# A change to a kernel

A Trainium2 kernel in raw Bass. Each change is traced through the code before it is run; then its result is given, and at the end why.

## The inputs

From the reference program:

~~~python
D_MODEL = 1024
BATCH = 1
SEQ = 256
DEPTH = 2
CHUNK = 64
HEAD_DIM = 64
N_MIXERS = 4
GROUP_WIDTH = D_MODEL // N_MIXERS
D_MIX = N_MIXERS * GROUP_WIDTH
SWA_HEADS = GROUP_WIDTH // HEAD_DIM
SWA_KV_HEADS = SWA_HEADS // 2
SWA_WINDOW = 128
SWA_WIN_CHUNKS = -(-SWA_WINDOW // CHUNK)
DSA_HEADS = GROUP_WIDTH // HEAD_DIM
DSA_Q_RANK = D_MODEL // 8
IDX_HEADS = 4
IDX_DIM = 32
DSA_TOPK = 256
DSA_QBLOCK = 128
MLSTM_HEADS = GROUP_WIDTH // HEAD_DIM
MLSTM_CONV = 4
S5_GROUP_CH = 16
S5_GROUPS = GROUP_WIDTH // S5_GROUP_CH
S5_STATE = 64
D_FF = 2816
N_SUB = 3
ALPHA = (2 * DEPTH) ** 0.25
BETA = (8 * DEPTH) ** -0.25
LN_EPS = 1e-5
NEG_INF = -1e30
N_SOFTMAX_HEADS = SWA_HEADS + DSA_HEADS
D_IN = sum(IN_SIZES)
kernel_name = "hybrid_chunk_causal_parallel_heads"
~~~

The reference program's inputs, by name, type and shape:

~~~text
x: float32 [1, 256, 1024]
c: float32 [1, 1024]
ada_w: float32 [2, 1024, 9216]
ada_b: float32 [2, 9216]
ln_g: float32 [2, 3, 1024]
ln_b: float32 [2, 3, 1024]
ffn_w13: float32 [2, 2, 1024, 5632]
ffn_w2: float32 [2, 2, 2816, 1024]
w_in: float32 [2, 1024, 2092]
w_out: float32 [2, 1024, 1024]
sinks: float32 [2, 4]
w_uq: float32 [2, 128, 256]
w_iq: float32 [2, 128, 128]
conv_w: float32 [2, 4, 512]
conv_b: float32 [2, 512]
ig_b: float32 [2, 4]
fg_b: float32 [2, 4]
mh_norm_g: float32 [2, 256]
lam_re: float32 [2, 16, 64]
lam_im: float32 [2, 16, 64]
log_step: float32 [2, 16]
b_re: float32 [2, 16, 64, 16]
b_im: float32 [2, 16, 64, 16]
c_re: float32 [2, 16, 16, 64]
c_im: float32 [2, 16, 16, 64]
d_skip: float32 [2, 256]
glu_w: float32 [2, 256, 256]
glu_b: float32 [2, 256]
~~~

## The kernel

This version passes the check below. Parts that the changes do not touch are left out, as marked.

~~~python
from contextlib import ExitStack
import concourse.bass as bass
from concourse import mybir
F32 = mybir.dt.float32
F32R = mybir.dt.float32r
BF16 = mybir.dt.bfloat16
ALU = mybir.AluOpType
ACT = mybir.ActivationFunctionType
AX = mybir.AxisListType.X
P = 128
D = 1024
KT = D // P
T = 256
DEPTH = 2
D_FF = 2816
CW = 256
CHUNKS = D_FF // CW
MIX_CHUNKS = 6
GPL = 2 * CHUNKS + MIX_CHUNKS
G_MIX = CHUNKS
G_FFN2 = CHUNKS + MIX_CHUNKS
HD = 64
H = 4
N_SUB = 3
ALPHA = (2 * DEPTH) ** 0.25
LN_EPS = 1e-5
NEG = -1e30
TAKEN = -3e38
TOPK = 64
IDX_SCALE = (32 * 4) ** -0.5
SLOPES = [2.0 ** -(i + 1) for i in range(8)]
SLOPES_A, SLOPES_B = SLOPES[0::2], SLOPES[1::2]
MAGIC = 1.5 * 2.0 ** 23
INV_2PI = 0.15915494309189535
TWO_PI_1, TWO_PI_2, TWO_PI_3 = 6.28125, 1.9350051879882812e-3, 3.0198289163009303e-07
PI_BELOW = 3.1415925
GELU_C, GELU_S = 0.044715, 0.7978845608028654
C_QA, C_KA, C_VA, C_CQ, C_KB, C_VB, C_KI, C_WI, C_QK, C_VC, C_IG, C_FG, C_OC, C_UD = (
    0, 256, 384, 512, 640, 704, 768, 800, 804, 1316, 1572, 1576, 1580, 1836)
MIX_PIECES = [
    [(0, C_UD, 256), (256, C_KI, 32), (288, C_KI, 32), (320, C_KI, 32), (352, C_KI, 32), (384, C_CQ, 128)],
    [(0, C_VB, 64), (64, C_VA, 128), (192, C_WI, 4), (196, C_KB, 64), (260, C_KB, 64), (324, C_IG, 4), (328, C_FG, 4)],
    [(0, C_QK, 512)],
    [(0, C_QA, 256), (256, C_KA, 64), (320, C_KA, 64), (384, C_KA + 64, 64), (448, C_KA + 64, 64)],
    [(0, C_VC, 256)],
    [(0, C_OC, 256)],
]
OUT_TILES = [[6, 7], [2, 3], [0], [1], [4], [5]]
LOADS = [2] * CHUNKS + [len(p) for p in MIX_PIECES] + [2] * CHUNKS
LOADS_PER_LAYER = [sum(LOADS[s::2]) for s in range(2)]
R_LNG, R_LNB, R_CW, R_CB, R_MHG, R_DS, R_GB, R_LR, R_LI, ROWS = 0, 24, 48, 64, 68, 70, 72, 74, 82, 90
PARAM_DMAS = 24
AW = 512
BLOCKS = 9 * D // AW
FIRST = 2 * D // AW
ADA = {(0, 0): dict(zip(range(10), range(0, 10))), (0, 1): dict(zip(range(10), range(12, 22))),
       (1, 0): dict(zip((0, 1, 2, 3, 4, 7, 8, 9), range(22, 30))), (1, 1): dict(zip((0, 1), (30, 31)))}
ADA_MIX = {0: (10, 11), 1: ()}
TURN_ORDER = [0, 1, 4, 5, 2, 3, 6, 7]
HT = T // 2
TABLE_STEPS = (1, 2, 4, 8, 16, 32, 64)
ROT_STEPS = 6 * len(TABLE_STEPS)
NZ = 24
def trunk(nc, x, c, ada_w, ada_b, ln_g, ln_b, ffn_w13, ffn_w2, w_in, w_out, sinks, w_uq, w_iq,
          conv_w, conv_b, ig_b, fg_b, mh_norm_g, lam_re, lam_im, log_step, b_re, b_im, c_re, c_im,
          d_skip, glu_w, glu_b, out):
    ctx = ExitStack()
    with ctx:
        def sb(name, shape, dt=F32):
            offset[name] = (nc.sbuf_base + 31) // 32 * 32
            return ctx.enter_context(nc.sbuf_tensor(name, shape, dt))
        def over(name, of, shape, skip=0):
            return nc.alloc_sbuf_tensor_at(name, shape, F32R, offset=offset[of] + 4 * skip)
        sems, offset = {}, {}
        def sem(name):
            if name not in sems:
                sems[name] = ctx.enter_context(nc.semaphore(name))
            return sems[name]
        w_in_ring = [sb(f"w_in_ring{s}", [P, KT, 512]) for s in range(2)]
        w_out_ring = [sb(f"w_out_ring{s}", [P, 2, D]) for s in range(2)]
        arena = sb("arena", [P, 6144])
        ada_w_sb = arena[:, 0:8 * AW].rearrange("p (t n) -> p t n", n=AW)
        h_ring = arena[:, 4608:5632].rearrange("p (s n) -> p s n", n=T)
        silu_ring = arena[:, 5632:6144].rearrange("p (s n) -> p s n", n=T)
# ... lines 85 to 89 left out
        uT = sb("uT", [P, KT, T])
# ... lines 91 to 114 left out
        mod_a = sb("mod_a", [P, N_SUB, 8])
        mod_b = sb("mod_b", [P, N_SUB, 8])
# ... lines 117 to 135 left out
        uT_lo = sb("uT_lo", [P, KT, T])
# ... lines 137 to 149 left out
        u_hi, u_lo = over("u_hi", "uT", [P, KT, T]), over("u_lo", "uT_lo", [P, KT, T])
# ... lines 151 to 163 left out
        PS = ctx.enter_context(nc.psum_tensor("PS", [P, 8, 512], F32))
# ... lines 165 to 169 left out
        def heads(ap):
            return ap.rearrange("p (t h) -> p t h", t=2)
        def col(r, k=0):
            return prm[:, r + k:r + k + 1]
        block = ctx.enter_context(nc.Block())
        def settle(eng):
            eng.wait_ge(sem("const_step"), 1)
        def waited(eng):
            eng.sem_inc(sem("waits_passed"), 1)
        def w_in_tile(ring, slot, ft):
            return ring[slot][:, :, :].rearrange("p k (h f c) -> p k h f c", h=2, f=2)[:, :, :, ft, :]
        def ff_tile(l, f, c):
            return l * 44 + 22 * f + 2 * c
        def ff_group(f, c):
            return (0, G_FFN2)[f] + c
        def in_loads(l, g):
            return 16 * (l * LOADS_PER_LAYER[g % 2] + sum(LOADS[g % 2:g + 1:2]))
        def ring_use(l, g):
            return l * (GPL // 2) + g // 2
        def ada_at(n):
            return divmod(FIRST + n, BLOCKS)
        def mod_of(n):
            return 4 * ada_at(n)[1]
        @block.sync
        def _(sp):
            sp.dma_start(c_sb[:, :], c.rearrange("o (p t) -> p (o t)", t=8)).then_inc(sem("c_loaded"), 16)
            def load_ada(dst, n, loaded):
                if n:
                    sp.wait_ge(sem("acc_step"), n * 8)
                l, block = ada_at(n)
                sp.dma_start(dst[:, :, :], ada_w[l, :, block * AW:(block + 1) * AW].rearrange("(p t) n -> p t n", t=8)
                             ).then_inc(sem(loaded), 16)
            def load_ada_first(t):
                sp.dma_start(ada_first[t], ada_w[0].rearrange("(p t) n -> p t n", t=8)[:, t, 0:2 * D]
                             ).then_inc(sem(f"ada_first_loaded{t}"), 16)
# ... lines 205 to 211 left out
            def load_ffn_in(l, f, slot, column, use):
                sp.wait_ge(sem(f"w_in_used{slot}"), use + 1)
                waited(sp)
                for half, off in ((0, 0), (1, D_FF)):
                    cols = slice(column + off, column + off + CW)
                    sp.dma_start(w_in_ring[slot][:, :, half * CW:(half + 1) * CW],
                                 ffn_w13[l:l + 1, f, :, cols].rearrange("o (t p) n -> p (o t) n", p=P)
                                 ).then_inc(sem(f"w_in_loaded{slot}"), 16)
            def load_ffn_out(l, f, slot, column, use):
                sp.wait_ge(sem(f"w_out_used{slot}"), use + 1)
                waited(sp)
                sp.dma_start(w_out_ring[slot][:, :, :],
                             ffn_w2[l:l + 1, f, column:column + CW, :].rearrange("o (t p) n -> p (o t) n", p=P)
                             ).then_inc(sem(f"w_out_loaded{slot}"), 16)
            def load_ln(l, s):
                for k, src in enumerate((ln_g, ln_b)):
                    sp.dma_start(ln_bc[:, k, :], src[l:l + 1, s, :].to_broadcast([P, D])
                                 ).then_inc(sem("ln_bc_loaded"), 16)
            for l in range(DEPTH):
                L = slice(l, l + 1)
# ... lines 232 to 245 left out
                for r, src in ((R_LR, lam_re), (R_LI, lam_im)):
                    sp.dma_start(prow[r:r + 8, :], src[L].rearrange("o (i two) p -> (o i) (two p)", two=2)).then_inc(pl, 16)
                for half in range(2):
                    sp.dma_start(log_dt[64 * half:64 * half + 64, :],
                                 log_step[L].rearrange("o (i two) -> two (o i)", two=2)[half:half + 1].to_broadcast([64, 8]),
                                 allow_slow_non_contiguous=True).then_inc(pl, 16)
                for k, src in enumerate((b_re, b_im)):
                    sp.dma_start(b_raw[:, k, :, :], src[L].rearrange("o (i two) p c -> (two p) (o i) c", two=2)).then_inc(pl, 16)
                for k, src in enumerate((c_re, c_im)):
                    for rep in range(2):
# ... lines 256 to 264 left out
                def load_beside(f, c):
                    if c + 1 < CHUNKS:
                        g = ff_group(f, c + 1)
                        if l == 0 and f == 0 and c == 0:
                            sp.wait_ge(sem("ada_first_step"), 6)
                        load_ffn_in(l, f, g % 2, (c + 1) * CW, ring_use(l, g))
                        load_ffn_out(l, f, g % 2, (c + 1) * CW, ring_use(l, g))
                    if c in ADA[l, f]:
                        load_ada(ada_w_sb, ADA[l, f][c], "ada_loaded")
# ... lines 274 to 278 left out
                def load_mix_in(m):
                    g = G_MIX + m
                    slot = g % 2
                    sp.wait_ge(sem(f"w_in_used{slot}"), ring_use(l, g) + 1)
                    waited(sp)
                    for dst, src, w in MIX_PIECES[m]:
                        sp.dma_start(w_in_ring[slot][:, :, dst:dst + w],
                                     w_in[L, :, src:src + w].rearrange("o (t p) n -> p (o t) n", p=P)
                                     ).then_inc(sem(f"w_in_loaded{slot}"), 16)
                def load_mix_out(m):
                    g = G_MIX + m
                    slot = g % 2
                    sp.wait_ge(sem(f"w_out_used{slot}"), ring_use(l, g if m < 4 else g - 2) + 1)
                    waited(sp)
                    t0, tn = OUT_TILES[m][0], len(OUT_TILES[m])
                    at = 1 if m >= 4 else 0
                    sp.dma_start(w_out_ring[slot][:, at:at + tn, :],
                                 w_out[L, t0 * P:(t0 + tn) * P, :].rearrange("o (t p) n -> p (o t) n", p=P)
                                 ).then_inc(sem(f"w_out_loaded{slot}"), 16)
# ... lines 298 to 329 left out
        def _(pe):
# ... lines 331 to 341 left out
            def turn(src, l, s):
                for tt in range(2):
                    if s is not None:
                        pe.wait_ge(sem("xn_act"), l * 6 + (2 * s + tt + 1))
                        if tt == 1:
                            pe.wait_ge(sem("xn_dve"), l * 3 + (s + 1))
                    for j in TURN_ORDER:
                        mm = pe.transpose(PS[:, 4 + j // 2, (j % 2) * T + tt * P:(j % 2) * T + (tt + 1) * P],
                                          src[:, tt, j * P:(j + 1) * P], ident[:, :])
                        if tt == 1:
                            mm.then_inc(sem("x_turned"), 1)
            def spread_gate(n, hf):
                pe.wait_ge(sem("diag_ready"), n * 2 + (hf + 1))
                if hf == 1:
                    pe.wait_ge(sem("gate_ready"), n * 2 + hf)
                pe.matmul(PS[:, 7, :], ones[:, :], diag, start=True, stop=True).then_inc(sem("gate_spread"), 1)
            def seed_y():
                for b in range(4):
                    pe.matmul(PS[:, b, :], zeros_bf[0:1, 0:P], zeros_bf[0:1, :], start=True, stop=False)
            def ada_sum(n, out, acc=acc):
                pe.wait_ge(sem("acc_step"), n * 8 + 8)
                for a in range(AW // P):
                    mm = pe.matmul(out[:, a:a + 1], acc[:, a * P:(a + 1) * P], ones[:, 0:1], start=True, stop=True)
                mm.then_inc(sem("ada_summed"), 1)
            def ffn_chunk(l, f, c):
                slot = ff_group(f, c) % 2
                tile = ff_tile(l, f, c)
                first, last = c == 0, c == CHUNKS - 1
                for ft in range(2):
                    pe.wait_ge(sem("w_in_split"), tile + (ft + 1))
                    pe.wait_ge(sem("h_done"), tile + (ft + 1))
                    lo = w_in_tile(w_in_lo, slot, ft)
                    for half in range(2):
                        for i, kt in enumerate(TURN_ORDER):
                            if first and ft == 0 and half == 0 and i % 2 == 0:
                                pe.wait_ge(sem("uT_split"), l * 8 + (4 * f + i // 2 + 1))
                            hi = w_in_hi[ft][:, kt, half, :]
                            y = PS[:, 4 + ft, half * T:(half + 1) * T]
                            pe.matmul(y, hi, u_hi[:, kt, :], start=(i == 0), stop=False)
                            pe.matmul(y, hi, u_lo[:, kt, :], start=False, stop=False)
                            mm = pe.matmul(y, lo[:, kt, half, :], u_hi[:, kt, :], start=False, stop=(i == KT - 1))
                    mm.then_inc(sem("ag_ready"), 1)
                if first and l == 0 and f == 0:
                    pe.wait_ge(sem("consts_ready"), 7)
                    pe.wait_ge(sem("mod_step"), 4)
                    pe.wait_ge(sem("y_read"), 4)
                    seed_y()
                if c - 1 in ADA[l, f]:
                    n = ADA[l, f][c - 1]
                    if c == 7 and l == 0:
                        pe.wait_ge(sem("mod_ready"), (1, 4)[f])
                    at = 4 * (n - ADA[l, f][0])
                    ada_sum(n, PS[:, 6, at:at + 4])
                for k, (tt, ft) in enumerate(((0, 0), (0, 1), (1, 0), (1, 1)) if last else ((0, 0), (1, 0), (0, 1), (1, 1))):
                    if tt == 0:
                        pe.wait_ge(sem("w_out_split"), tile + (ft + 1))
                        pe.wait_ge(sem("h_done"), tile + (ft + 3))
                    for hf in range(2):
                        tok, cols = slice(tt * P, (tt + 1) * P), slice(hf * 512, (hf + 1) * 512)
                        h_hi, h_lo = h_parts[:, 2 + ft, tok], h_parts[:, ft, tok]
                        y = PS[:, 2 * tt + hf, :]
# ... lines 403 to 411 left out
            def release_out(slot):
                pe.drain().then_inc(sem(f"w_out_used{slot}"), 1)
# ... lines 414 to 422 left out
            for l in range(DEPTH):
# ... lines 424 to 452 left out
                turn(xn, l, 0)
                pe.wait_ge(sem("uT_act"), l * 12 + 8)
                pe.wait_ge(sem("uT_dve"), l * 12 + 8)
                pe.wait_ge(sem("y_read"), l * 12 + 8)
                def z_out(n):
                    if n == 3:
                        pe.wait_ge(sem("gate_ready"), l * 6 + 4)
                    if n >= 4:
                        pe.wait_ge(sem("z_read"), l * NZ + (n - 3))
                    return PS[:, 4 + n % 4, 0:T]
                def z_feature(n, slot, c0, m=P):
                    o = z_out(n)
                    for kt in range(KT):
                        mm = pe.matmul(o[0:m, :], w_in_ring[slot][:, kt, c0:c0 + m], uT[:, kt, :],
                                       start=(kt == 0), stop=(kt == KT - 1))
                    mm.then_inc(sem("z_ready"), 1)
                def z_token(n, slot, c0, w, tt):
                    o = z_out(n)
                    for kt in range(KT):
                        mm = pe.matmul(o[:, 0:w], uT[:, kt, tt * P:(tt + 1) * P], w_in_ring[slot][:, kt, c0:c0 + w],
                                       start=(kt == 0), stop=(kt == KT - 1))
                    mm.then_inc(sem("z_ready"), 1)
                def chunk_in(m):
                    g = G_MIX + m
                    pe.wait_ge(sem(f"w_in_loaded{g % 2}"), in_loads(l, g))
                def chunk_done(m):
                    pe.drain().then_inc(sem(f"w_in_used{(G_MIX + m) % 2}"), 1)
                def s5_inputs(b):
                    if b >= 2:
                        pe.wait_ge(sem("bu_read"), l * 4 + (b - 1))
                    for k in range(2):
                        i = 2 * b + k
                        q, t = i % 4, i // 4
                        for ri in range(2):
                            mm = pe.matmul(PS[:, 2 * (b % 2) + k, ri * T:(ri + 1) * T],
                                           bbT[32 * q:32 * q + 32, ri, t, :], udT[32 * q:32 * q + 32, t, :],
                                           start=True, stop=True)
                    mm.then_inc(sem("bu_ready"), 1)
                def scores(q_of, k_of, rows_of, signal):
                    for h in range(H):
                        r = rows_of(h)
                        for tt, w in ((0, P), (1, T)):
                            mm = pe.matmul(PS[:, h, (0, P)[tt]:(0, P)[tt] + w], q_of(h)[r, tt * P:(tt + 1) * P],
                                           k_of(h)[r, 0:w], start=True, stop=True)
                    mm.then_inc(sem(signal), 1)
                def half(h):
                    return slice(64 * (h % 2), 64 * (h % 2) + 64)
                chunk_in(0)
# ... lines 501 to 549 left out
                def turn_probs(src, signal):
                    for b, c0 in enumerate((0, P, 2 * P)):
                        for h in range(H):
                            mm = pe.transpose(PS[:, 4 + b, h * P:(h + 1) * P], src[:, h, c0:c0 + P], ident[:, :])
                        mm.then_inc(sem(signal), 1)
                def mix_values(pt, v_of, bank):
                    for h in range(H):
                        o = PS[half(h), bank, (h // 2) * T:(h // 2 + 1) * T]
                        ptv = pt[:, :, :].rearrange("p h n -> p (h n)")
                        mm = pe.matmul(o[:, 0:P], v_of(0, h), ptv[:, h * P:(h + 1) * P], start=True, stop=True)
                        for kt in range(2):
                            mm = pe.matmul(o[:, P:T], v_of(kt, h), ptv[:, 512 * (kt + 1) + h * P:512 * (kt + 1) + (h + 1) * P],
                                           start=(kt == 0), stop=(kt == 1))
                    return mm
# ... lines 564 to 572 left out
                pe.wait_ge(sem("ptb_ready"), l * 3 + 3)
                mix_values(work[1], lambda kt, h: tokv[:, kt, 0:64], 4).then_inc(sem("ob_ready"), 1)
                pe.wait_ge(sem("pa_ready"), l * 2 + 2)
                pe.wait_ge(sem("ob_read"), l + 1)
# ... lines 577 to 598 left out
                def y_chunk(m):
                    g = G_MIX + m
                    pe.wait_ge(sem(f"w_out_loaded{g % 2}"), ring_use(l, g if m < 2 else g + 2) * 16 + 16)
                    for k, kt in enumerate(OUT_TILES[m]):
                        for b in range(4):
                            tt, hf = b // 2, b % 2
                            pe.matmul(PS[:, b, :], oT[:, kt, tt * P:(tt + 1) * P],
                                      w_out_ring[g % 2][:, k, hf * 512:(hf + 1) * 512], start=False, stop=False)
                    pe.drain().then_inc(sem(f"w_out_used{g % 2}"), 1)
# ... lines 608 to 664 left out
        def _(v):
# ... lines 666 to 681 left out
            def ada_first_step(t):
                v.wait_ge(sem(f"ada_first_loaded{t}"), 16)
                if t == 0:
                    v.tensor_scalar(acc_w, ada_first[t], cs[:, t:t + 1], None, ALU.mult).then_inc(sem("ada_first_step"), 1)
                else:
                    v.wait_ge(sem("ada_first_step"), t)
                    v.scalar_tensor_tensor(acc_w, ada_first[t], cs[:, t:t + 1], acc_w, ALU.mult, ALU.add
                                           ).then_inc(sem("ada_first_step"), 1)
            def first_mods():
                v.wait_ge(sem("consts_ready"), 7)
                kts = lambda ap, g: ap.rearrange("p (h i) -> p h i", h=2)[:, :, 2 * g:2 * g + 2]
                for g in range(2):
                    v.wait_ge(sem("first_summed"), g + 1)
                    v.scalar_tensor_tensor(kts(mod_a[:, 0, :], g), kts(PS[:, 3 - g, 8:16], g), 1.0, kts(abT[:, 8:16], g),
                                           ALU.add, ALU.add).then_inc(sem("mod_step"), 1)
                    v.tensor_tensor(kts(mod_b[:, 0, :], g), kts(PS[:, 3 - g, 0:8], g), kts(abT[:, 0:8], g), ALU.add
                                    ).then_inc(sem("mod_step"), 1)
            def ada_block(n, buf, loaded, count, acc=acc, summed=None):
                v.wait_ge(sem(loaded), count * 16)
                if summed:
                    v.wait_ge(sem("ada_summed"), summed)
                for t in range(8):
                    if t == 0:
                        v.tensor_scalar(acc[:, :], buf[:, t, :], cs[:, t:t + 1], None, ALU.mult).then_inc(sem("acc_step"), 1)
                    else:
                        v.wait_ge(sem("acc_step"), n * 8 + t)
                        v.scalar_tensor_tensor(acc[:, :], buf[:, t, :], cs[:, t:t + 1], acc[:, :], ALU.mult, ALU.add
                                               ).then_inc(sem("acc_step"), 1)
            def mod_cols(n, count, bank, at):
                v.wait_ge(sem("ada_summed"), n + count)
                l, block = ada_at(n)
                bias = l * 72 + 4 * block
                w = 4 * count
                k = mod_of(n)
                v.tensor_tensor(mod[:, k:k + w], PS[:, bank, at:at + w], abT[:, bias:bias + w], ALU.add
                                ).then_inc(sem("mod_ready"), 1)
            def mod_ab(s, lng, n, mods):
                v.wait_ge(sem("mod_ready"), mods)
                sh, scl = mod[:, 24 * s:24 * s + 8], mod[:, 24 * s + 8:24 * s + 16]
                g, b = prm[:, R_LNG + 8 * lng:R_LNG + 8 * lng + 8], prm[:, R_LNB + 8 * lng:R_LNB + 8 * lng + 8]
                v.scalar_tensor_tensor(mod_a[:, s, :], scl, 1.0, g, ALU.add, ALU.mult).then_inc(sem("mod_step"), 1)
                v.wait_ge(sem("mod_step"), n * 3 + 1)
                v.scalar_tensor_tensor(t8, scl, 1.0, b, ALU.add, ALU.mult).then_inc(sem("mod_step"), 1)
                v.wait_ge(sem("mod_step"), n * 3 + 3)
                v.tensor_tensor(mod_b[:, s, :], t8, sh, ALU.add).then_inc(sem("mod_step"), 1)
            def u_low(k, split):
                two = slice(2 * k, 2 * k + 2)
                if k < 2:
                    v.wait_ge(sem("uT_high_act"), split * 2 + (k + 1))
                else:
                    v.wait_ge(sem("uT_high_dve"), split * 2 + (k - 1))
                v.tensor_tensor(u_lo[:, two, :], uT_lo[:, two, :], u_hi[:, two, :].bitcast(F32), ALU.subtract
                                ).then_inc(sem("uT_split"), 1)
            def evac_uT(s, turned, ab, split=None):
                dst = uT if split is None else uT_lo
                v.wait_ge(sem("mod_step"), ab * 3 + 1)
                for j in range(4, KT):
                    if j == 6 and split is not None:
                        v.wait_ge(sem("uT_dve"), turned // 2 + 2)
                        v.tensor_copy(u_hi[:, 4:6, :], uT_lo[:, 4:6, :]).then_inc(sem("uT_high_dve"), 1)
                        for k in (0, 2):
                            u_low(k, split)
                    if j % 2 == 0:
                        v.wait_ge(sem("x_turned"), turned + (TURN_ORDER.index(j + 1) + 1))
                    v.tensor_scalar(dst[:, j, :], PS[:, 4 + j // 2, (j % 2) * T:(j % 2 + 1) * T], mod_a[:, s, j:j + 1], mod_b[:, s, j:j + 1],
                                    ALU.mult, ALU.add).then_inc(sem("uT_dve"), 1)
                if split is None:
                    return
                v.wait_ge(sem("uT_dve"), turned // 2 + 4)
                v.tensor_copy(u_hi[:, 6:8, :], uT_lo[:, 6:8, :]).then_inc(sem("uT_high_dve"), 1)
                for k in (1, 3):
                    u_low(k, split)
            def gate_diag(s, n, mods, hf):
                v.wait_ge(sem("mod_ready"), mods)
                if hf:
                    v.wait_ge(sem("gate_spread"), n * 2 + 1)
                k = 24 * s + 16 + 4 * hf
                v.tensor_tensor(diag.rearrange("p (a b) -> p a b", a=4), ident[:, :].unsqueeze(1).to_broadcast([P, 4, P]),
                                mod[:, k:k + 4].unsqueeze(2).to_broadcast([P, 4, P]), ALU.mult
                                ).then_inc(sem("diag_ready"), 1)
            def ffn_tile(ft, tile):
                v.wait_ge(sem("silu_ready"), tile + (ft + 1))
                v.tensor_tensor(h_ring[:, ft, :], silu_ring[:, ft, :], PS[:, 4 + ft, T:2 * T], ALU.mult
                                ).then_inc(sem("h_step"), 1)
                v.wait_ge(sem("h_step"), tile * 2 + (2 * ft + 1))
                v.tensor_copy(h_parts[:, 2 + ft, :], h_ring[:, ft, :]).then_inc(sem("h_step"), 1)
                v.wait_ge(sem("h_step"), tile * 2 + (2 * ft + 2))
                v.tensor_tensor(h_parts[:, ft, :], h_ring[:, ft, :], h_parts[:, 2 + ft, :].bitcast(F32), ALU.subtract
                                ).then_inc(sem("h_done"), 1)
            def w_in_low(slot, ft, tile):
                v.wait_ge(sem("w_in_high"), tile + 1)
                v.tensor_tensor(w_in_tile(w_in_lo, slot, ft), w_in_tile(w_in_ring, slot, ft), w_in_hi[ft][:, :, :, :].bitcast(F32),
                                ALU.subtract).then_inc(sem("w_in_split"), 1)
            def w_out_low(slot, ft, tile):
                v.wait_ge(sem("w_out_high"), tile + 1)
                v.tensor_tensor(w_out_lo[slot][:, ft, :], w_out_ring[slot][:, ft, :], w_out_hi[ft][:, :].bitcast(F32), ALU.subtract
                                ).then_inc(sem("w_out_split"), 1)
            def ffn_chunk(l, f, c):
                slot = ff_group(f, c) % 2
                tile = ff_tile(l, f, c)
                for ft in range(2):
                    w_out_low(slot, ft, tile + ft)
                for ft in range(2):
                    ffn_tile(ft, tile)
                    if c != CHUNKS - 1:
                        w_in_low(1 - slot, ft, tile + (2 + ft))
                if c in ADA[l, f]:
                    n = ADA[l, f][c]
                    ada_block(n, ada_w_sb, "ada_loaded", n + 1 if n < 11 else n, summed=n)
            def deepnorm(l, s):
# ... lines 792 to 794 left out
                def neg_mean(tt):
                    v.wait_ge(sem("rstd_ready"), n * 2 + (tt + 1))
                    v.tensor_scalar(nmr[:, tt:tt + 1], mv[:, tt, 0:1], rstd[:, tt:tt + 1], -1.0, ALU.mult, ALU.mult
                                    ).then_inc(sem("nmr_ready"), 1)
                for tt in range(2):
# ... lines 800 to 818 left out
                    v.wait_ge(sem("mv_ready"), n * 2 + (tt + 1))
                    v.tensor_scalar(var_eps[:, tt:tt + 1], mv[:, tt, 1:2], LN_EPS, None, ALU.add).then_inc(sem("var_ready"), 1)
                neg_mean(1)
                v.wait_ge(sem("nmr_ready"), n * 2 + 2)
                v.tensor_scalar(xn[:, 1, 0:512], xn[:, 1, 0:512], rstd[:, 1:2], nmr[:, 1:2], ALU.mult, ALU.add
                                ).then_inc(sem("xn_dve"), 1)
            def residual(l, s, k):
                n, tt = l * 3 + s, k // 2
                if k % 2 == 0:
                    v.wait_ge(sem("ln_bc_loaded"), (n + 1) * 32)
                    v.wait_ge(sem("xn_act"), n * 2 + (tt + 1))
                    if tt == 1:
                        v.wait_ge(sem("xn_dve"), n + 1)
                    v.tensor_tensor(x_sb[:, tt, :], xn[:, tt, :], ln_bc[:, 0, :], ALU.mult).then_inc(sem("x_step"), 1)
                else:
                    v.wait_ge(sem("x_step"), n * 2 + (tt + 1))
                    v.tensor_tensor(x_sb[:, tt, :], x_sb[:, tt, :], ln_bc[:, 1, :], ALU.add).then_inc(sem("x_ready"), 1)
# ... lines 836 to 848 left out
            for l in range(DEPTH):
                step = [0]
                STEPS = 27
                def s5(ins):
                    ins.then_inc(sem("s5_step"), 1)
                    step[0] += 1
                    v.wait_ge(sem("s5_step"), l * STEPS + step[0])
                lr, li = prm[:, R_LR:R_LR + 8], prm[:, R_LI:R_LI + 8]
                def s5_angles():
                    v.wait_ge(sem("prm_ready"), l + 1)
                    v.wait_ge(sem("dt_ready"), l + 1)
                    v.tensor_tensor(S5["lrdt"], lr, S5["dt"], ALU.mult).then_inc(sem("lrdt_ready"), 1)
                    s5(v.tensor_tensor(S5["th"], li, S5["dt"], ALU.mult))
                    s5(v.tensor_scalar(S5["n"], S5["th"], INV_2PI, MAGIC, ALU.mult, ALU.add))
                    s5(v.tensor_scalar(S5["n"], S5["n"], MAGIC, None, ALU.subtract))
                    s5(v.scalar_tensor_tensor(S5["r"], S5["n"], -TWO_PI_1, S5["th"], ALU.mult, ALU.add))
                    s5(v.scalar_tensor_tensor(S5["r"], S5["n"], -TWO_PI_2, S5["r"], ALU.mult, ALU.add))
                    s5(v.scalar_tensor_tensor(S5["r"], S5["n"], -TWO_PI_3, S5["r"], ALU.mult, ALU.add))
                    v.tensor_scalar(S5["r0"], S5["r"], PI_BELOW, -PI_BELOW, ALU.min, ALU.max).then_inc(sem("angle_ready"), 1)
                def s5_poles():
                    v.wait_ge(sem("sin_ready"), l + 1)
                    s5(v.tensor_tensor(S5["sh2"], S5["sinh"], S5["sinh"], ALU.mult))
                    s5(v.tensor_scalar(S5["cos"], S5["sh2"], -2.0, 1.0, ALU.mult, ALU.add))
                    v.tensor_copy(cos_t[:, :, 1:2], S5["cos"].unsqueeze(2)).then_inc(sem("rot_start"), 1)
                    v.tensor_copy(sin_t[:, :, 1:2], S5["sin"].unsqueeze(2)).then_inc(sem("rot_start"), 1)
                    s5(v.tensor_tensor(S5["a_re"], S5["rho"], S5["cos"], ALU.mult))
                    s5(v.tensor_tensor(S5["a_im"], S5["rho"], S5["sin"], ALU.mult))
                    s5(v.tensor_scalar(S5["am1"], S5["a_re"], 1.0, None, ALU.subtract))
                def s5_inverse():
                    s5(v.tensor_tensor(S5["t1"], lr, lr, ALU.mult))
                    s5(v.tensor_tensor(S5["t2"], li, li, ALU.mult))
                    s5(v.tensor_tensor(S5["den"], S5["t1"], S5["t2"], ALU.add))
                    s5(v.reciprocal(S5["rden"], S5["den"]))
                    s5(v.tensor_tensor(S5["k1"], S5["am1"], lr, ALU.mult))
                    s5(v.tensor_tensor(S5["k2"], S5["a_im"], li, ALU.mult))
                def s5_gains():
                    s5(v.tensor_tensor(S5["k1"], S5["k1"], S5["k2"], ALU.add))
                    s5(v.tensor_tensor(S5["k_re"], S5["k1"], S5["rden"], ALU.mult))
                    s5(v.tensor_tensor(S5["k3"], S5["a_im"], lr, ALU.mult))
                    s5(v.tensor_tensor(S5["k4"], S5["am1"], li, ALU.mult))
                    s5(v.tensor_tensor(S5["k3"], S5["k3"], S5["k4"], ALU.subtract))
                    s5(v.tensor_tensor(S5["k_im"], S5["k3"], S5["rden"], ALU.mult))
                def table_ops(k, ops):
# ... lines 892 to 898 left out
                    for op in ops:
# ... lines 900 to 904 left out
                        elif op == 4:
                            v.wait_ge(sem("rot_step"), at + 4)
                            v.tensor_tensor(cos_t[:, :, hi], t4[0], t4[1], ALU.subtract).then_inc(sem("rot_step"), 1)
                        else:
                            v.wait_ge(sem("rot_step"), at + 4)
                            v.tensor_tensor(sin_t[:, :, hi], t4[2], t4[3], ALU.add).then_inc(sem("rot_step"), 1)
                TABLE_AT = {4: ((0, range(6)), (1, range(6))), 5: ((2, range(6)), (3, range(6))), 6: ((4, range(6)),),
# ... lines 912 to 969 left out
                def tiles2(ap):
                    return ap.rearrange("p (a b) -> p a b", a=2)
                def halves(ap):
                    return ap.rearrange("p a (h n) -> p a h n", h=2)
                def turns(table, tl):
                    return table[:, tl, 0:HT].unsqueeze(2).to_broadcast([P, 2, 2, HT])
# ... lines 976 to 988 left out
                def s5_scan(b, hf):
                    if hf:
                        v.wait_ge(sem("carry_step"), l * 6 + 6)
                    else:
                        v.wait_ge(sem("rotated_in"), l * 8 + 2 * (b + 1))
                    cols = slice(hf * HT, (hf + 1) * HT)
                    for i in (2 * b, 2 * b + 1):
                        for st, first in ((st_re, S5["k1"]), (st_im, S5["k2"])):
                            ins = v.tensor_tensor_scan(st[:, i, cols], S5["rho"][:, i:i + 1].to_broadcast([P, HT]), st[:, i, cols],
                                                       first[:, i:i + 1] if hf else 0.0, ALU.mult, ALU.add)
                    ins.then_inc(sem("scanned"), 1)
                def s5_carry():
                    v.wait_ge(sem("scanned"), l * 8 + 4)
                    e_re, e_im = st_re[:, :, HT - 1], st_im[:, :, HT - 1]
                    co, si = cos_t[:, :, HT], sin_t[:, :, HT]
                    v.tensor_tensor(S5["t1"], e_re, co, ALU.mult).then_inc(sem("carry_step"), 1)
                    v.tensor_tensor(S5["t2"], e_im, si, ALU.mult).then_inc(sem("carry_step"), 1)
                    v.tensor_tensor(S5["k3"], e_re, si, ALU.mult).then_inc(sem("carry_step"), 1)
                    v.tensor_tensor(S5["k4"], e_im, co, ALU.mult).then_inc(sem("carry_step"), 1)
                    v.wait_ge(sem("carry_step"), l * 6 + 4)
                    v.tensor_tensor(S5["k1"], S5["t1"], S5["t2"], ALU.subtract).then_inc(sem("carry_step"), 1)
                    v.tensor_tensor(S5["k2"], S5["k3"], S5["k4"], ALU.add).then_inc(sem("carry_step"), 1)
                def s5_rotate_out(b):
# ... lines 1012 to 1036 left out
                lf, bsum, gmx = (work[3][0:H, k, 0:T] for k in (1, 2, 3))
                v.scalar_tensor_tensor(lf, rows[:, 1, :], 0.0, lf, ALU.min, ALU.subtract).then_inc(sem("lf_step"), 1)
                s5_scan(3, 0)
                s5_carry()
# ... lines 1041 to 1043 left out
                v.wait_ge(sem("lf_step"), l * 4 + 2)
                v.tensor_tensor(rows[:, 2, :], rows[:, 0, :], bsum, ALU.subtract).then_inc(sem("lf_step"), 1)
                v.wait_ge(sem("lf_step"), l * 4 + 3)
                v.tensor_tensor_scan(gmx, ones[0:H, 0:1].to_broadcast([H, T]), rows[:, 2, :], 0.0, ALU.mult, ALU.max
                                     ).then_inc(sem("lf_step"), 1)
                v.wait_ge(sem("lf_step"), l * 4 + 4)
                v.tensor_scalar(rows[:, 1, :], gmx, -1.0, None, ALU.mult).then_inc(sem("rows_ready"), 1)
                v.scalar_tensor_tensor(rows[:, 3, :], bsum, -1.0, gmx, ALU.mult, ALU.subtract).then_inc(sem("rows_ready"), 1)
                v.wait_ge(sem("idx_read"), l + 1)
                for h in range(H):
                    if h:
                        v.wait_ge(sem("idx_sum"), l * 9 + 2 * h)
                    for tt, cols in ((0, slice(0, P)), (1, slice(P, 384))):
                        w = tokv[:, tt, 192 + h:193 + h]
                        src = work[0][:, h, cols]
                        if h == 0:
                            v.tensor_scalar(sc[:, cols], src, w, None, ALU.mult).then_inc(sem("idx_sum"), 1)
                        else:
                            v.scalar_tensor_tensor(sc[:, cols], src, w, sc[:, cols], ALU.mult, ALU.add
# ... lines 1063 to 1086 left out
                for h in range(H):
                    v.scalar_tensor_tensor(work[1][:, h, :], dist[:, :], -SLOPES_B[h], sc[:, :], ALU.mult, ALU.add
                                           ).then_inc(sem("sel_step"), 1)
                def logits(bias, dst, ready, read, mx, nmx, name, sink):
                    v.wait_ge(sem(ready), l + 1)
                    v.scalar_tensor_tensor(dst[:, :, :], PS[:, 0:4, 0:384], HD ** -0.5, bias[:, :, :], ALU.mult, ALU.add
                                           ).then_inc(sem(read), 1)
                    v.wait_ge(sem(read), l + 1)
                    for tt, cols in ((0, slice(0, P)), (1, slice(P, 384))):
                        v.tensor_reduce(heads(mx)[:, tt, :], dst[:, :, cols], AX, ALU.max).then_inc(sem(name + "_max"), 1)
                    v.wait_ge(sem(name + "_max"), l * 2 + 2)
                    if sink is not None:
                        v.tensor_tensor(mx, mx, sink, ALU.max).then_inc(sem(name + "_smax"), 1)
                        v.wait_ge(sem(name + "_smax"), l + 1)
                    v.tensor_scalar(nmx, mx, -1.0, None, ALU.mult).then_inc(sem(name + "_nmax"), 1)
                v.wait_ge(sem("sel_step"), l * 6 + 6)
                logits(work[1], work[0], "sb_ready", "sb_read", mx_b, nmx_b, "b", None)
# ... lines 1104 to 1119 left out
                logits(bias_a, work[2], "sa_ready", "sa_read", mx_a, nmx_a, "a", sk)
                v.tensor_tensor(ds_a, sk, mx_a, ALU.subtract).then_inc(sem("sink_arg"), 1)
                v.wait_ge(sem("yd_ready"), l + 1)
                v.wait_ge(sem("rotated_out"), l * 8 + 8)
# ... lines 1124 to 1171 left out
                def over_e(ap):
                    return ap.unsqueeze(2).to_broadcast([P, 8, HD])
# ... lines 1174 to 1181 left out
                v.wait_ge(sem("hn_step"), l * 5 + 1)
                v.tensor_scalar(mu, s1, 1.0 / HD, None, ALU.mult).then_inc(sem("hn_step"), 1)
                v.wait_ge(sem("hn_step"), l * 5 + 2)
                v.tensor_tensor(hs8, hs8, over_e(mu), ALU.subtract).then_inc(sem("hn_step"), 1)
                v.wait_ge(sem("hn_step"), l * 5 + 3)
                v.tensor_tensor(hn8, hs8, hs8, ALU.mult).then_inc(sem("hn_step"), 1)
# ... lines 1188 to 1212 left out
                        gate_diag(2, l * 3 + 2, (4, 7)[l], (c - 6) // 2)
                if l + 1 < DEPTH:
                    mod_cols(14, 8, 6, 8)
                    mod_ab(0, 2, l * 3 + 3, 5)
                    w_in_low(0, 0, ff_tile(l + 1, 0, 0))
                deepnorm(l, 2)
                if l + 1 == DEPTH:
                    for k in range(4):
                        residual(l, 2, k)
                if l + 1 < DEPTH:
                    evac_uT(0, l * 24 + 24, l * 3 + 4, l * 2 + 2)
                    w_in_low(0, 1, ff_tile(l + 1, 0, 0) + 1)
        @block.scalar
        def _(a):
            a.wait_ge(sem("c_loaded"), 16)
            a.activation(cs[:, :], c_sb[:, :], ACT.Silu).then_inc(sem("cs_ready"), 1)
            def evac_uT(s, turned, ab, split=None):
                dst = uT if split is None else uT_lo
                for j in range(4):
                    if j % 2 == 0:
                        a.wait_ge(sem("mod_step"), ab * 3 + 1 if turned else j + 2)
                        a.wait_ge(sem("x_turned"), turned + (TURN_ORDER.index(j + 1) + 1))
                    a.activation(dst[:, j, :], PS[:, 4 + j // 2, (j % 2) * T:(j % 2 + 1) * T], ACT.Identity, bias=mod_b[:, s, j:j + 1],
                                 scale=mod_a[:, s, j:j + 1]).then_inc(sem("uT_act"), 1)
                    if j % 2 and split is not None:
                        a.wait_ge(sem("uT_act"), turned // 2 + (j + 1))
                        a.activation(u_hi[:, j - 1:j + 1, :], uT_lo[:, j - 1:j + 1, :], ACT.Copy).then_inc(sem("uT_high_act"), 1)
            def normalise(l, s):
                n = l * 3 + s
                for tt, cols in ((0, slice(0, D)), (1, slice(512, D))):
                    a.wait_ge(sem("nmr_ready"), n * 2 + (tt + 1))
                    a.activation(xn[:, tt, cols], xn[:, tt, cols], ACT.Identity, bias=nmr[:, tt:tt + 1],
                                 scale=rstd[:, tt:tt + 1]).then_inc(sem("xn_act"), 1)
            def copy_gate(n, factor, hf):
                a.wait_ge(sem("gate_spread"), n * 2 + (hf + 1))
                a.activation(gate_bc[:, hf * 512:(hf + 1) * 512], PS[:, 7, :], ACT.Copy, scale=factor
                             ).then_inc(sem("gate_ready"), 1)
            def silu_tile(ft, tile):
                a.wait_ge(sem("ag_ready"), tile + (ft + 3))
                a.wait_ge(sem("h_done"), tile + (ft + 1))
                a.activation(silu_ring[:, ft, :], PS[:, 4 + ft, 0:T], ACT.Silu).then_inc(sem("silu_ready"), 1)
            def w_in_high(slot, ft, tile):
                a.wait_ge(sem("ag_ready"), tile + 1)
                a.activation(w_in_hi[ft][:, :, :, :], w_in_tile(w_in_ring, slot, ft), ACT.Copy).then_inc(sem("w_in_high"), 1)
            def w_out_high(l, f, c):
                g = ff_group(f, c)
                slot = g % 2
                a.wait_ge(sem(f"w_out_loaded{slot}"), ring_use(l, g) * 16 + 16)
                a.wait_ge(sem(f"w_out_used{1 - slot}"), ring_use(l, g - 1) + 2)
                for ft in range(2):
                    a.activation(w_out_hi[ft][:, :], w_out_ring[slot][:, ft, :], ACT.Copy).then_inc(sem("w_out_high"), 1)
            def ffn_chunk(l, f, c):
                last = c == CHUNKS - 1
                slot = ff_group(f, c) % 2
                tile = ff_tile(l, f, c)
                for ft in range(2):
                    silu_tile(ft, tile)
                    if not last:
                        if ft == 0:
                            a.wait_ge(sem(f"w_in_loaded{1 - slot}"), in_loads(l, ff_group(f, c + 1)))
                        w_in_high(1 - slot, ft, tile + (2 + ft))
                if not last:
                    w_out_high(l, f, c + 1)
# ... lines 1276 to 1280 left out
            for l in range(DEPTH):
# ... lines 1282 to 1295 left out
                a.wait_ge(sem("bb_turned"), l + 1)
                a.activation(bbT[:, :, :, :].rearrange("p a b c -> p (a b c)"), PS[:, 7, :], ACT.Copy).then_inc(sem("bbT_ready"), 1)
                a.wait_ge(sem("c_turned"), l + 1)
                a.activation(cT[:, :, :, :].rearrange("p a b c -> p (a b c)"), PS[:, 7, :], ACT.Copy).then_inc(sem("cT_ready"), 1)
                normalise(l, 0)
                evac_uT(1, l * 24 + 8, l * 3 + 2)
                def z_in(n):
                    a.wait_ge(sem("z_ready"), l * NZ + (n + 1))
                    return PS[:, 4 + n % 4, 0:T]
                def z_copy(n, dst, w=T):
                    a.activation(dst, z_in(n)[:, 0:w], ACT.Copy).then_inc(sem("z_read"), 1)
                z_copy(0, udT[:, 0, :])
                z_copy(1, udT[:, 1, :])
# ... lines 1309 to 1343 left out
                def exps(p, nmx, rs, name, ready):
                    a.wait_ge(sem(ready), l + 1)
                    for tt, cols in ((0, slice(0, P)), (1, slice(P, 384))):
                        for h in range(H):
                            a.activation(p[:, h, cols], p[:, h, cols], ACT.Exp, bias=heads(nmx)[:, tt, h:h + 1],
                                         accum_out=heads(rs)[:, tt, h:h + 1]).then_inc(sem(name), 1)
# ... lines 1350 to 1363 left out
                a.wait_ge(sem("ob_ready"), l + 1)
                a.activation(oT[:, 2:4, :].rearrange("p a b -> p (a b)"), PS[:, 4, :], ACT.Copy).then_inc(sem("ob_read"), 1)
                a.wait_ge(sem("rows_ready"), l * 2 + 2)
                for b in range(3):
                    a.wait_ge(sem("pta_turned"), l * 3 + (b + 1))
                    a.activation(pta[:, b * 512:(b + 1) * 512], PS[:, 4 + b, :], ACT.Copy).then_inc(sem("pta_ready"), 1)
                a.wait_ge(sem("gb_half_ready"), l + 1)
                a.wait_ge(sem("glu_ready"), l + 1)
# ... lines 1372 to 1375 left out
                a.wait_ge(sem("oa_ready"), l + 1)
                a.activation(oT[:, 0:2, :].rearrange("p a b -> p (a b)"), PS[:, 4, :], ACT.Copy).then_inc(sem("oa_read"), 1)
                a.wait_ge(sem("cols_ready"), l * 2 + 2)
                a.activation(enm, nmcol, ACT.Exp)
# ... lines 1380 to 1403 left out
        def _(g):
# ... lines 1405 to 1433 left out
            def powers(l, s):
                n = l * 3 + s
                for tt in range(2):
                    g.wait_ge(sem("var_ready"), n * 2 + (tt + 1))
                    g.tensor_tensor(rstd[:, tt:tt + 1], var_eps[:, tt:tt + 1], neg_half[:, 0:1], ALU.pow
                                    ).then_inc(sem("rstd_ready"), 1)
            for l in range(DEPTH):
                powers(l, 0)
                for b in range(4):
# ... lines 1443 to 1445 left out
                    g.tensor_tensor(st_re[:, tl, :], st_re[:, tl, :], t_re, ALU.add).then_inc(sem("rotated_in"), 1)
                    g.tensor_tensor(st_im[:, tl, :], st_im[:, tl, :], t_im, ALU.subtract).then_inc(sem("rotated_in"), 1)
                for b in range(4):
                    tl = slice(2 * b, 2 * b + 2)
                    g.wait_ge(sem("rotating_out"), l * 4 + (b + 1))
                    t4 = [tmp[q].rearrange("p (a b) -> p a b", a=2) for q in range(4)]
                    g.tensor_tensor(st_re[:, tl, :], t4[0], t4[1], ALU.subtract).then_inc(sem("rotated_out"), 1)
                    g.tensor_tensor(st_im[:, tl, :], t4[2], t4[3], ALU.add).then_inc(sem("rotated_out"), 1)
                g.tensor_scalar(gb_half[:, 0:2], prm[:, R_GB:R_GB + 2], 0.5, 0.0, ALU.mult, ALU.add).then_inc(sem("gb_half_ready"), 1)
                def normalise(p, ri, ready, signal):
                    g.wait_ge(sem(ready), l + 1)
                    for tt, c0, w in ((0, 0, P), (1, P, T)):
                        g.tensor_tensor(p[:, :, c0:c0 + w], p[:, :, c0:c0 + w],
                                        heads(ri)[:, tt, :].unsqueeze(2).to_broadcast([P, H, w]), ALU.mult
                                        ).then_inc(sem(signal), 1)
# ... lines 1461 to 1469 left out
_INS = ["x", "c", "ada_w", "ada_b", "ln_g", "ln_b", "ffn_w13", "ffn_w2", "w_in", "w_out", "sinks", "w_uq", "w_iq",
        "conv_w", "conv_b", "ig_b", "fg_b", "mh_norm_g", "lam_re", "lam_im", "log_step", "b_re", "b_im", "c_re",
        "c_im", "d_skip", "glu_w", "glu_b"]
def kernel(**inputs):
# ... lines 1474 to 1479 left out
    for name in _INS:
        a = _np.ascontiguousarray(inputs[name])
        arrays[f"in_{name}_dram"] = a
        args.append(nc.dram_tensor(f"in_{name}_dram", a.shape, _mybir.dt.from_np(a.dtype), kind="ExternalInput").ap())
    args.append(nc.dram_tensor("out_0_dram", (1, T, D), _mybir.dt.from_np(_np.dtype("float32")), kind="ExternalOutput").ap())
# ... lines 1485 to 1488 left out
~~~

## The check

Each version is built for the chip and then run in the instruction-level simulator with its race detector on. The run must end, and the outputs must be finite and agree with the reference within bounds. A version can fail by a data race, a semaphore race, a deadlock, NaN or inf, wrong values, a read of memory that it has not written, or a refusal by the build. The simulator fills memory that was never written with NaN and refuses most reads of bytes that still belong to an earlier tile.

## Change 1, to the kernel above

~~~diff
--- before.py
+++ after.py
@@ -57,6 +57,7 @@
        (1, 0): dict(zip((0, 1, 2, 3, 4, 7, 8, 9), range(22, 30))), (1, 1): dict(zip((0, 1), (30, 31)))}
 ADA_MIX = {0: (10, 11), 1: ()}
 TURN_ORDER = [0, 1, 4, 5, 2, 3, 6, 7]
+KT_ORDER = [0, 4, 1, 5, 2, 6, 3, 7]
 HT = T // 2
 TABLE_STEPS = (1, 2, 4, 8, 16, 32, 64)
 ROT_STEPS = 6 * len(TABLE_STEPS)
@@ -372,9 +373,9 @@
                     pe.wait_ge(sem("h_done"), tile + (ft + 1))
                     lo = w_in_tile(w_in_lo, slot, ft)
                     for half in range(2):
-                        for i, kt in enumerate(TURN_ORDER):
-                            if first and ft == 0 and half == 0 and i % 2 == 0:
-                                pe.wait_ge(sem("uT_split"), l * 8 + (4 * f + i // 2 + 1))
+                        for i, kt in enumerate(KT_ORDER):
+                            if first and ft == 0 and half == 0:
+                                pe.wait_ge(sem("uT_split"), l * 16 + (8 * f + i + 1))
                             hi = w_in_hi[ft][:, kt, half, :]
                             y = PS[:, 4 + ft, half * T:(half + 1) * T]
                             pe.matmul(y, hi, u_hi[:, kt, :], start=(i == 0), stop=False)
@@ -724,33 +725,32 @@
                 v.scalar_tensor_tensor(t8, scl, 1.0, b, ALU.add, ALU.mult).then_inc(sem("mod_step"), 1)
                 v.wait_ge(sem("mod_step"), n * 3 + 3)
                 v.tensor_tensor(mod_b[:, s, :], t8, sh, ALU.add).then_inc(sem("mod_step"), 1)
-            def u_low(k, split):
-                two = slice(2 * k, 2 * k + 2)
-                if k < 2:
-                    v.wait_ge(sem("uT_high_act"), split * 2 + (k + 1))
+            def u_low(kt, split):
+                if kt < 4:
+                    v.wait_ge(sem("uT_high_act"), split * 4 + (kt + 1))
                 else:
-                    v.wait_ge(sem("uT_high_dve"), split * 2 + (k - 1))
-                v.tensor_tensor(u_lo[:, two, :], uT_lo[:, two, :], u_hi[:, two, :].bitcast(F32), ALU.subtract
+                    v.wait_ge(sem("uT_high_dve"), split * 4 + (kt - 3))
+                v.tensor_tensor(u_lo[:, kt, :], uT_lo[:, kt, :], u_hi[:, kt, :].bitcast(F32), ALU.subtract
                                 ).then_inc(sem("uT_split"), 1)
+            def evac_tile(s, turned, j, dst):
+                if j % 2 == 0:
+                    v.wait_ge(sem("x_turned"), turned + (TURN_ORDER.index(j + 1) + 1))
+                v.tensor_scalar(dst[:, j, :], PS[:, 4 + j // 2, (j % 2) * T:(j % 2 + 1) * T], mod_a[:, s, j:j + 1], mod_b[:, s, j:j + 1],
+                                ALU.mult, ALU.add).then_inc(sem("uT_dve"), 1)
             def evac_uT(s, turned, ab, split=None):
-                dst = uT if split is None else uT_lo
                 v.wait_ge(sem("mod_step"), ab * 3 + 1)
+                if split is None:
+                    for j in range(4, KT):
+                        evac_tile(s, turned, j, uT)
+                    return
                 for j in range(4, KT):
-                    if j == 6 and split is not None:
-                        v.wait_ge(sem("uT_dve"), turned // 2 + 2)
-                        v.tensor_copy(u_hi[:, 4:6, :], uT_lo[:, 4:6, :]).then_inc(sem("uT_high_dve"), 1)
-                        for k in (0, 2):
-                            u_low(k, split)
-                    if j % 2 == 0:
-                        v.wait_ge(sem("x_turned"), turned + (TURN_ORDER.index(j + 1) + 1))
-                    v.tensor_scalar(dst[:, j, :], PS[:, 4 + j // 2, (j % 2) * T:(j % 2 + 1) * T], mod_a[:, s, j:j + 1], mod_b[:, s, j:j + 1],
-                                    ALU.mult, ALU.add).then_inc(sem("uT_dve"), 1)
-                if split is None:
-                    return
-                v.wait_ge(sem("uT_dve"), turned // 2 + 4)
-                v.tensor_copy(u_hi[:, 6:8, :], uT_lo[:, 6:8, :]).then_inc(sem("uT_high_dve"), 1)
-                for k in (1, 3):
-                    u_low(k, split)
+                    evac_tile(s, turned, j, uT_lo)
+                    if j > 4:
+                        u_low(j - 1, split)
+                    v.wait_ge(sem("uT_dve"), turned // 2 + (j - 3))
+                    v.tensor_copy(u_hi[:, j, :], uT_lo[:, j, :]).then_inc(sem("uT_high_dve"), 1)
+                    u_low(j - 4, split)
+                u_low(7, split)
             def gate_diag(s, n, mods, hf):
                 v.wait_ge(sem("mod_ready"), mods)
                 if hf:
@@ -1235,8 +1235,9 @@
                     a.activation(dst[:, j, :], PS[:, 4 + j // 2, (j % 2) * T:(j % 2 + 1) * T], ACT.Identity, bias=mod_b[:, s, j:j + 1],
                                  scale=mod_a[:, s, j:j + 1]).then_inc(sem("uT_act"), 1)
                     if j % 2 and split is not None:
-                        a.wait_ge(sem("uT_act"), turned // 2 + (j + 1))
-                        a.activation(u_hi[:, j - 1:j + 1, :], uT_lo[:, j - 1:j + 1, :], ACT.Copy).then_inc(sem("uT_high_act"), 1)
+                        for k in (j - 1, j):
+                            a.wait_ge(sem("uT_act"), turned // 2 + (k + 1))
+                            a.activation(u_hi[:, k, :], uT_lo[:, k, :], ACT.Copy).then_inc(sem("uT_high_act"), 1)
             def normalise(l, s):
                 n = l * 3 + s
                 for tt, cols in ((0, slice(0, D)), (1, slice(512, D))):
~~~

### Trace

1. The hunks, in order.
   - A new constant `KT_ORDER = [0, 4, 1, 5, 2, 6, 3, 7]`.
   - PE `ffn_chunk`: the contraction follows `KT_ORDER`. The first pass waits on `uT_split` for every tile, at `l * 16 + (8 * f + i + 1)`. Banks 4 and 5, `u_hi` and `u_lo` are involved.
   - DVE: `u_low` handles one tile, `evac_tile` is split out, and `evac_uT` interleaves evacuation, copy and subtraction. Semaphores `uT_dve`, `uT_high_dve`, `uT_high_act`, `uT_split`.
   - ACT `evac_uT`: one two-tile copy becomes two one-tile copies, each with its own `uT_act` wait and `uT_high_act` increment.

2. Contraction order. `KT_ORDER` holds each of 0 to 7 once. At i=0, kt=0 has `start=True`; at i=7, kt=7 gives the last product `stop=True`. Weights and activations are both indexed by `kt`, so the sum has the same terms. Only the fp32 rounding order moves.

3. Does the DVE raise `uT_split` in the order PE assumes?
   - j=4: evacuate 4, copy 4, `u_low(0)`.
   - j=5: evacuate 5, `u_low(4)`, copy 5, `u_low(1)`.
   - j=6: evacuate 6, `u_low(5)`, copy 6, `u_low(2)`.
   - j=7: evacuate 7, `u_low(6)`, copy 7, `u_low(3)`; then `u_low(7)`.

   The subtractions run 0, 4, 1, 5, 2, 6, 3, 7, which is `KT_ORDER`. Each split gives 8 increments, so the bases for (l, f) are 0, 8, 16, 24. The printed call `evac_uT(0, l * 24 + 24, l * 3 + 4, l * 2 + 2)` at l=0 is split 2, and PE at l=1, f=0 waits from 17 to 24. Splits 0 and 1 precede it with 16 increments. The calls for those two splits are left out; the old base `l * 8 + 4 * f` with four increments per split implies the same two splits a layer.

4. Counts of the helper semaphores. ACT now raises `uT_high_act` four times per split, in order 0, 1, 2, 3; `u_low(kt)` waits for `split * 4 + kt + 1`. For split 2 and kt=2 that is 11, the third copy of that split. DVE raises `uT_high_dve` four times, and `u_low(4)` to `u_low(7)` wait for +1 to +4. Each semaphore has one incrementing engine, so no foreign increment can meet a wait.

   `uT_act` and `uT_dve` still gain 4 per evacuation, split or not. With `turned` 8 per evacuation, `turned // 2` is the right base: for `turned` = 24 it is 12, and j=5 waits for 14, covering evacuations 4 and 5. PE's mixer waits at `l * 12 + 8` keep their meaning.

5. Data dependences per tile. Tile 0: the ACT evacuation writes `uT_lo[:, 0]`; the copy waits `uT_act` +1 and writes `u_hi[:, 0]`; `u_low(0)` waits for that copy, then subtracts in place through the alias `u_lo`. The copy has therefore read `uT_lo` before it is overwritten.

   Tile 4: copy 4 waits `uT_dve` +1, and `u_low(4)` waits `uT_high_dve` +1. Tile 7: copy 7 waits `uT_dve` +4, and the final `u_low(7)` waits +4. Every same-engine read after write has its semaphore; the Trainium skill's VectorE page says that the DRAIN does not make such a read safe.

6. PE reads. At i=1, PE waits for 2, so `u_low(4)` is done, which implies copy 4 of `u_hi`. At i=7 it waits for 8, after `u_low(7)`. Half 1, and ft=1, come after all eight. Later chunks do not wait and need none.

7. Can PE write bank 4 while ACT still reads it? Tiles 0 and 1 both lie in bank 4: columns 0:256 and 256:512. Formerly the first `uT_split` followed a copy that waited for both evacuations. Now copy 0 waits only for `uT_act` +1, while PE starts writing columns 0:256 after `u_low(0)`.

   Bytes first: tile 0's read is finished by the `uT_act` wait, and columns 256:512 are written only in half 1, after all eight waits, including the one behind copy 1, which waits for evacuation 1.

   The bank remains. Copy 0 sits inside `if j % 2`, so evacuation 1 is ahead of it on the ACT queue. The Trainium skill's PSUM page calls the ScalarE queue strict FIFO; the ScalarE page lets back-to-back ACTIVATEs overlap by about 93 ns. Both are 256-column activations, near 400 ns or more each, and evacuation 1 carries two pointer operands. Started first, with only that overlap, evacuation 1 ends well before copy 0 raises its semaphore; DVE's subtraction follows before PE may go. Passing code also relies on a later completion covering earlier work on one queue: `s5_scan` signals only its last scan. The bank question closes on this order, though not on a direct wait.

8. Other banks. ft=0 writes only bank 4. Bank 5, with tiles 2 and 3, is first written in ft=1, after all eight subtractions, which cover the ACT evacuations. Banks 6 and 7 are read by the DVE evacuations, and those finish before `u_low(7)`.

9. Can the interleave deadlock? DVE now blocks on `u_low(0)` before evacuating 5, and on `u_low(2)` before evacuating 7. `u_low(0)` needs ACT evacuations 0 and 1 with `x_turned` +2; `u_low(2)` needs ACT evacuations 2 and 3 with `x_turned` +6. `turn` issues its eight transposes for tt=1 without waiting for DVE evacuations in between, and ACT waits inside `evac_uT` only on `mod_step` and `x_turned`. For the first split ACT wants `mod_step` 4, and `first_mods`, on the DVE, makes 4 increments. The DVE call there is left out; `mod_ab` leaves `n * 3 + 4` behind, so the `ab * 3 + 1` wait means all of those increments when `ab` is 1. No cycle appears.

10. Waits kept and operands. `evac_tile` waits on `x_turned` for even j: j=4 gives index 3, hence +4; j=6 gives +8. The unsplit path runs the same four evacuations into `uT`. New operands are 2-D slices `[P, 256]` of the same fp32 and F32R tensors, from partition 0, legal on both engines. `u_hi` over `uT` is first overwritten after `x_turned`, raised behind PE's earlier reads of `uT` in its in-order matmul stream. No buffer grows.

11. Weighing. No fault was found. The riskiest access is PE's first write to bank 4 against ACT's read of tile 1; it closes because copy 0 follows evacuation 1 on ACT's FIFO, through `uT_high_act` and `uT_split`. The forecast is a pass, with a small residue for the bank check and the unseen call sites.

Verdict before the run: it passes the check (chance of passing: 90 in 100).

### Result

The version passed the check. It also gave the right result on a Trainium2 chip.

## Why change 1 passed

A near version failed with a data race:

~~~text
PsumBankConflict: PSUM bank conflict (core 0): PE WRITE(PS) and the earlier Activation READ(PS) both use PSUM bank 4, partitions 0-31, and nothing orders them: the earlier instruction is Activation instruction #6 and engine PE is only synchronized with Activation instructions through #5.
Prior Instruction I-10571 : ACT Activation out=[dt.float32@uT_lo_set+256:[[2048, 128], [1, 256]]] in=[dt.float32@PS_set+2304:[[4096, 128], [1, 256]], dt.float32@mod_b_set+1:[[24, 128], [1, 1]], dt.float32@mod_a_set+1:[[24, 128], [1, 1]], 0] func=ActivationFunctionType.Identity  update:S[uT_act]++1
[cut]
~~~

From that version to this one:

~~~diff
--- before.py
+++ after.py
@@ -1235,7 +1235,8 @@
                     a.activation(dst[:, j, :], PS[:, 4 + j // 2, (j % 2) * T:(j % 2 + 1) * T], ACT.Identity, bias=mod_b[:, s, j:j + 1],
                                  scale=mod_a[:, s, j:j + 1]).then_inc(sem("uT_act"), 1)
-                    if split is not None:
-                        a.wait_ge(sem("uT_act"), turned // 2 + (j + 1))
-                        a.activation(u_hi[:, j, :], uT_lo[:, j, :], ACT.Copy).then_inc(sem("uT_high_act"), 1)
+                    if j % 2 and split is not None:
+                        for k in (j - 1, j):
+                            a.wait_ge(sem("uT_act"), turned // 2 + (k + 1))
+                            a.activation(u_hi[:, k, :], uT_lo[:, k, :], ACT.Copy).then_inc(sem("uT_high_act"), 1)
             def normalise(l, s):
                 n = l * 3 + s
~~~

The weak point is PE's first write to bank 4. Of the `uT_split` increments it now awaits only the first, while bank 4 also holds tile 1, which ACT evacuates. In the ACT hunk both one-tile copies sit under `if j % 2 and split is not None`, so ACT's order is evacuation 0, evacuation 1, copy 0, copy 1. Copy 0 raises `uT_high_act`, `u_low(0)` waits for it, and PE waits for `u_low(0)`'s `uT_split`. Synchronizing with copy 0 thus also covers evacuation 1, which stands earlier on the same queue.

The near version copied inside every trip under `if split is not None`: evacuation 0, copy 0, evacuation 1. Its message names an Identity read at `PS_set+2304`, which is 4·512+256, tile 1 in bank 4. It says PE is synchronized only through Activation #5 while that read is #6, so #5 is likely copy 0.

The deciding rule, two engines on one bank need an order whatever the columns, is in the message and on the Trainium skill's PSUM page. That ordering with a compute instruction covers earlier compute instructions of its engine shows in the message's "through #5"; the PSUM page gives ScalarE a strict FIFO queue. The near version on a chip: not run.

The trace in hindsight. The forecast was right. Step 7 decided it: evacuation 1 precedes copy 0 on ACT, the very order the near version lacked. Its timing estimate was not what the near version's message turned on; the message counts instructions in order.

Step 9 is false in "ACT waits inside `evac_uT` only on `mod_step` and `x_turned`": the split path also waits on `uT_act`, now at `turned // 2 + (k + 1)`. Those increments come from ACT's own earlier evacuations, so no cycle follows.

The recounted values 14, 11, +4 and +8 hold. Step 3's first two splits and step 9's first DVE call rested on left-out lines; the pass settles both for these inputs.

To carry over. When a PSUM evacuation is signalled per tile instead of per bank, check that the first signal releasing a writer on another engine still follows every read of that bank, not only of the tile's own columns.
